# A change to a kernel

A Trainium2 kernel in Tile for eight cores. Each change is traced through the code before it is run; then its result is given, and at the end why.

## The inputs

From the reference program:

~~~python
D_MODEL = 1024
BATCH = 1
SEQ = 512
DEPTH = 1
D_FOURIER = D_MODEL // 2
FOURIER_GROUPS = 4
D_SSM = D_MODEL // 2
SSM_GROUP = 16
SSM_GROUPS = D_SSM // SSM_GROUP
SSM_STATE = 64
N_DIRECTIONS = 2
DT_MIN = 1e-3
DT_MAX = 1e-1
N_BRANCHES = 2
D_IN = D_FOURIER + D_SSM + N_BRANCHES * D_MODEL
N_EXPERTS = 16
D_EXPERT = 2816
EC_CAPACITY = 2
PLE_DIM = 256
RMS_EPS = 1e-6
kernel_name = 'hybrid_fourier_s5_expert_choice_block'
_drawn_inputs = setup_float32
def setup_float32(seed: int = 0) -> dict:
    key = jax.random.key(0)
    ks = jax.random.split(key, 24)
    def nrm(k, shape, scale):
        return jax.random.normal(k, shape, jnp.float32) * scale
    L = DEPTH
    G, N = SSM_GROUPS, SSM_STATE
    return {
        'x': nrm(ks[0], (BATCH, SEQ, D_MODEL), 1.0),
        'p': nrm(ks[1], (DEPTH, BATCH, SEQ, PLE_DIM), 1.0),
        'g_mix': 1.0 + nrm(ks[2], (L, D_MODEL), 0.01),
        'w_in': nrm(ks[3], (L, D_MODEL, D_IN), D_MODEL ** -0.5),
        'w_fourier': nrm(ks[4], (L, D_FOURIER, D_MODEL), D_FOURIER ** -0.5),
        'ssm_a_re': -0.5 + nrm(ks[5], (L, N_DIRECTIONS, G, N), 0.01),
        'ssm_a_im': math.pi * jnp.arange(N, dtype=jnp.float32) + nrm(ks[6], (L, N_DIRECTIONS, G, N), 0.01),
        'ssm_log_dt': jax.random.uniform(ks[7], (L, N_DIRECTIONS, G), jnp.float32,
                                         math.log(DT_MIN), math.log(DT_MAX)),
        'ssm_b_re': nrm(ks[8], (L, N_DIRECTIONS, G, N, SSM_GROUP), (2 * SSM_GROUP) ** -0.5),
        'ssm_b_im': nrm(ks[9], (L, N_DIRECTIONS, G, N, SSM_GROUP), (2 * SSM_GROUP) ** -0.5),
        'ssm_c_re': nrm(ks[10], (L, N_DIRECTIONS, G, SSM_GROUP, N), SSM_STATE ** -0.5),
        'ssm_c_im': nrm(ks[11], (L, N_DIRECTIONS, G, SSM_GROUP, N), SSM_STATE ** -0.5),
        'ssm_d': nrm(ks[12], (L, D_SSM), 1.0),
        'w_glu': nrm(ks[13], (L, D_SSM, 2 * D_MODEL), D_SSM ** -0.5),
        'w_out': nrm(ks[14], (L, D_MODEL, D_MODEL), D_MODEL ** -0.5),
        'g_ffn': 1.0 + nrm(ks[15], (L, D_MODEL), 0.01),
        'w_router': nrm(ks[16], (L, D_MODEL, N_EXPERTS), D_MODEL ** -0.5),
        'w_exp_gate': nrm(ks[17], (L, N_EXPERTS, D_MODEL, D_EXPERT), D_MODEL ** -0.5),
        'w_exp_up': nrm(ks[18], (L, N_EXPERTS, D_MODEL, D_EXPERT), D_MODEL ** -0.5),
        'w_exp_down': nrm(ks[19], (L, N_EXPERTS, D_EXPERT, D_MODEL), D_EXPERT ** -0.5),
        'g_ple': 1.0 + nrm(ks[20], (L, D_MODEL), 0.01),
        'w_ple_gate': nrm(ks[21], (L, D_MODEL, D_MODEL), D_MODEL ** -0.5),
        'w_ple_proj': nrm(ks[22], (L, PLE_DIM, D_MODEL), PLE_DIM ** -0.5),
        'g_final': 1.0 + nrm(ks[23], (D_MODEL,), 0.01),
    }
def setup_float32(seed=0):
    import zlib
    import numpy as np
    out = dict(_drawn_inputs(seed))
    spreads = {}
    factors = {'g_mix': 7.202,
     'ssm_a_re': 27.376,
     'ssm_b_re': 3.505,
     'ssm_b_im': 3.344,
     'ssm_c_re': 3.53,
     'ssm_c_im': 3.298,
     'g_ffn': 6.582,
     'g_ple': 64.0,
     'g_final': 33.876,
     'w_ple_gate': 3.059}
    for name, (base, spread) in spreads.items():
        noise = np.random.default_rng([zlib.crc32(name.encode()), seed]).standard_normal(out[name].shape)
        drawn = base * np.exp(spread * noise) if base else spread * noise
        out[name] = __import__('jax').numpy.asarray(drawn.astype(out[name].dtype))
    for name, factor in factors.items():
        out[name] = (out[name] * factor).astype(out[name].dtype)
    return out
def setup_inputs():
    return {k: jnp.asarray(v).astype(jnp.bfloat16) for k, v in setup_float32(0).items()}
~~~

## The kernel

This version passes the check below. Parts that the changes do not touch are left out, as marked.

~~~python
import numpy as np
from concourse import mybir
import concourse.bass as bass
BF = mybir.dt.bfloat16
F32 = mybir.dt.float32
F16 = mybir.dt.float16
A = mybir.AluOpType
AF = mybir.ActivationFunctionType
AX = mybir.AxisListType
ET = mybir.EngineType
R8 = ("core_a", "core_b", "hbm")
GROUPS = [list(range(8))]
EPS = 1e-6
NW = 21
NX = 7
_dbg = lambda *a: None
MAGIC = 12582912.0
TWOPI = 6.283185
TINY = 1e-37
def input_shard_spec():
    return {
        "x": (None, R8, None),
        "w_fourier": (None, None, R8),
        "ssm_a_re": (None, None, R8, None),
        "ssm_a_im": (None, None, R8, None),
        "ssm_log_dt": (None, None, R8),
        "ssm_b_re": (None, None, R8, None, None),
        "ssm_b_im": (None, None, R8, None, None),
        "ssm_c_re": (None, None, R8, None, None),
        "ssm_c_im": (None, None, R8, None, None),
        "ssm_d": (None, R8),
        "w_out": (None, None, R8),
        "g_ffn": (None, R8),
        "w_router": (None, R8, None),
        "w_exp_gate": (None, R8, None, None),
        "w_exp_up": (None, R8, None, None),
        "w_exp_down": (None, R8, None, None),
        "w_ple_gate": (None, None, R8),
        "w_ple_proj": (None, None, R8),
        "g_final": (R8,),
    }
def _dft_tables():
    t = np.arange(512)
    ang = 2 * np.pi * ((t[:, None] * t[None, :]) % 512) / 512
    cs = (np.cos(ang) / np.sqrt(512)).reshape(4, 128, 512).transpose(1, 0, 2)
    ns = (-np.sin(ang) / np.sqrt(512)).reshape(4, 128, 512).transpose(1, 0, 2)
    seq = np.stack([cs, ns], axis=1)
    c = np.arange(128)
    angc = 2 * np.pi * ((c[:, None] * c[None, :]) % 128) / 128
    cc, sc = np.cos(angc) / np.sqrt(128), np.sin(angc) / np.sqrt(128)
    ch = np.stack([np.concatenate([cc[:, 64 * h:64 * h + 64], sc[:, 64 * h:64 * h + 64]], axis=1) for h in range(2)])
    return seq.astype(np.float16), ch.astype(np.float16)
def kernel(tc, ins, outs):
    nc = tc.nc
    V, S, P, T = nc.vector, nc.scalar, nc.gpsimd, nc.tensor
    ld = nc.sync.dma_start
    seq_np, ch_np = _dft_tables()
    seq_dram = nc.inline_tensor(seq_np, name="dft_seq")
    ch_dram = nc.inline_tensor(ch_np, name="dft_ch")
    own_np = np.zeros((8, 32), np.float32)
    for r in range(8):
        own_np[r, 2 * r] = 1.0
        own_np[r, 16 + 2 * r + 1] = 1.0
    own_dram = nc.inline_tensor(own_np, name="own_sel")
    pid = nc.sync.partition_id()
    sync_dep = mybir.DependencyInfo(mybir.DependencyClass.Sync, mybir.DependencyReason.DATA)
    stream = []
    def wload(out, in_):
        i = ld(out=out, in_=in_)
        if len(stream) >= 3:
            tc.add_manual_dep(i.ins, stream[-3].ins.name, sync_dep, reason="few weight loads in flight")
        stream.append(i)
    def exchange(out, in_, pattern, kind):
        with tc.collective(replica_groups=GROUPS, shared_outs=[out], sems=1) as cc:
            (recv,) = cc.sems
            cc.remote_dma_broadcast_einops(out, in_, remote_sem=recv, **{kind: pattern})
            cc.wait_inc(recv, 16, acquire=[out])
    def exchanges(outs_, parts):
        with tc.collective(replica_groups=GROUPS, shared_outs=list(outs_), sems=len(outs_)) as cc:
            for out, sem, (in_, pattern, kind) in zip(outs_, cc.sems, parts):
                cc.remote_dma_broadcast_einops(out, in_, remote_sem=sem, **{kind: pattern})
            for out, sem in zip(outs_, cc.sems):
                cc.wait_inc(sem, 16, acquire=[out])
    def tt(eng, out, a, b, op=A.mult):
        return eng.tensor_tensor(out=out, in0=a, in1=b, op=op)
    from contextlib import ExitStack
    with ExitStack() as ctx:
        ctx.enter_context(tc.manual_schedule(engines={ET.SP, ET.PE, ET.DVE, ET.Activation}))
        cst = ctx.enter_context(tc.sbuf_pool(name="cst", bufs=1, side="right"))
        wp = ctx.enter_context(tc.sbuf_pool(name="wp", bufs=NW, side="right"))
        pp = ctx.enter_context(tc.psum_pool(name="pp", bufs=6))
        yp = ctx.enter_context(tc.psum_pool(name="yp", bufs=2))
        fctx = ExitStack()
        fp = fctx.enter_context(tc.sbuf_pool(name="fp", bufs=1, side="left"))
        s1 = ExitStack()
        sb = s1.enter_context(tc.sbuf_pool(name="s1", bufs=1, side="left"))
        def ps(name, shape, dt=F32):
            return pp.tile(shape, dt, name=name, tag="ps")
        x_sb = sb.tile([64, 1024], BF, name="x_sb")
        ld(out=x_sb[:], in_=ins["x"][0])
        ldt = sb.tile([128, 8], BF, name="ldt")
        ld(out=ldt[:], in_=ins["ssm_log_dt"][0].rearrange("d g -> (d g)").partition_broadcast(128))
        pa = sb.tile([128, 2, 8], BF, name="pa")
        for q, nm in enumerate(("ssm_a_re", "ssm_a_im")):
            for h in range(2):
                ld(out=pa[64 * h:64 * h + 64, q, :], in_=ins[nm][0].rearrange("d g n -> n (d g)"))
        gmix = sb.tile([128, 8], BF, name="gmix")
# ... lines 108 to 116 left out
        def load_chunk(i):
            kind, e, j = order[i]
            t = (wp if i % (NW + NX) < NW else wx2[0]).tile([128, 2048], BF, name="wc%d" % i, tag="wc")
            if kind == "d":
                v = t[:].rearrange("p (t n) -> p t n", t=2)
                for q in range(2):
                    wload(v[:, q, :], ins["w_exp_down"][0, e, 256 * j + 128 * q:256 * j + 128 * q + 128, :])
            else:
                v = t[:].rearrange("p (s n) -> p s n", s=8)
                src = ins["w_exp_gate" if kind == "g" else "w_exp_up"][0, e].rearrange("(s p) f -> p s f", p=128)
                for q in range(2):
                    wload(v[:, 4 * q:4 * q + 4, :], src[:, 4 * q:4 * q + 4, 256 * j:256 * j + 256])
            chunks[order[i]] = v
        wi = ins["w_in"][0].rearrange("(k p) n -> p k n", p=128)
        wus = sb.tile([128, 8, 64], BF, name="wus")
        ld(out=wus[:], in_=wi[:, :, bass.ds(pid * 64 + 512, 64)])
        bX = sb.tile([128, 8, 16], BF, name="bX")
        bY = sb.tile([128, 8, 16], BF, name="bY")
        cX = sb.tile([64, 2, 2, 64], BF, name="cX")
        cY = sb.tile([64, 2, 2, 64], BF, name="cY")
# ... lines 137 to 140 left out
        wuf = sb.tile([128, 8, 128], BF, name="wuf")
# ... lines 142 to 145 left out
        dvec = sb.tile([128, 64], BF, name="dvec")
        ld(out=dvec[:], in_=ins["ssm_d"][0].partition_broadcast(128))
        chm = sb.tile([128, 128], F16, name="chm")
        ld(out=chm[:], in_=ch_dram[bass.ds(pid % 2, 1), :, :].rearrange("a p n -> p (a n)"))
        seqm = sb.tile([128, 2, 4, 512], F16, name="seqm")
        for q in range(2):
            ld(out=seqm[:, q], in_=seq_dram[:, q, :, :])
        wg = sb.tile([128, 8, 2, 128], BF, name="wg")
        ld(out=wg[:, :, 0, :], in_=wi[:, :, bass.ds(pid * 128 + 1024, 128)])
        ld(out=wg[:, :, 1, :], in_=wi[:, :, bass.ds(pid * 128 + 2048, 128)])
        wfo = fp.tile([64, 8, 128], BF, name="wfo")
        ld(out=wfo[:], in_=ins["w_fourier"][0].rearrange("(r p) n -> p r n", p=64))
        wgl = fp.tile([64, 8, 2, 128], BF, name="wgl")
        for h in range(2):
            ld(out=wgl[:, :, h, :], in_=ins["w_glu"][0].rearrange("(r p) n -> p r n", p=64)[:, :, bass.ds(pid * 128 + 1024 * h, 128)])
        gffn = fp.tile([128, 1], BF, name="gffn")
        ld(out=gffn[:], in_=ins["g_ffn"][0].rearrange("(p o) -> p o", o=1))
        wr = fp.tile([128, 16], BF, name="wr")
        ld(out=wr[:], in_=ins["w_router"][0])
        own = fp.tile([128, 2, 16], F32, name="own")
        ld(out=own[:], in_=own_dram[bass.ds(pid, 1), :].rearrange("a (e x) -> (a e x)", e=2).partition_broadcast(128))
        woc = fp.tile([128, 8, 128], BF, name="woc")
# ... lines 168 to 170 left out
        wple = cst.tile([128, 8, 128], BF, name="wple")
        ld(out=wple[:], in_=ins["w_ple_gate"][0].rearrange("(r p) n -> p r n", p=128))
        wprj = cst.tile([128, 2, 128], BF, name="wprj")
        ld(out=wprj[:], in_=ins["w_ple_proj"][0].rearrange("(k p) n -> p k n", p=128))
        p_sb = cst.tile([128, 4, 256], BF, name="p_sb")
        ld(out=p_sb[:], in_=ins["p"][0, 0].rearrange("(k p) n -> p k n", p=128))
        gple = cst.tile([128, 8], BF, name="gple")
        ld(out=gple[:], in_=ins["g_ple"][0].rearrange("(r p) -> p r", p=128))
        gfin = cst.tile([128, 128], BF, name="gfin")
# ... lines 180 to 182 left out
        idf = cst.tile([128, 128], F32, name="idf")
        P.memset(idf[:], 0.0)
        P.affine_select(out=idf[:], in_=idf[:], pattern=[[-1, 128]], compare_op=A.not_equal, fill=1.0, base=0, channel_multiplier=1)
        idb = cst.tile([128, 128], BF, name="idb")
        P.tensor_copy(out=idb[:], in_=idf[:])
        idh = cst.tile([128, 128], F16, name="idh")
        P.tensor_copy(out=idh[:], in_=idf[:])
        mhalf = cst.tile([128, 8], F32, name="mhalf")
        V.memset(mhalf[:], -0.5)
        ones = cst.tile([128, 1], F32, name="ones")
        V.memset(ones[:], 1.0)
        sgn = sb.tile([128, 2], F32, name="sgn")
# ... lines 195 to 197 left out
        hpi = sb.tile([128, 1], F32, name="hpi")
        V.memset(hpi[:], float(np.pi / 2))
        iota = sb.tile([128, 64], F32, name="iota")
        P.iota(iota[:], pattern=[[1, 64]], base=0, channel_multiplier=0, allow_small_or_imprecise_dtypes=True)
        iot = cst.tile([128, 64], F16, name="iot")
        P.iota(iot[:], pattern=[[1, 64]], base=0, channel_multiplier=0, allow_small_or_imprecise_dtypes=True)
        wf = sb.tile([128, 8, 17, 16], F16, name="wf")
        bpad = sb.tile([128, 8, 240], F16, name="bpad")
        selu = sb.tile([64, 4, 240], F16, name="selu")
        warm = cst.tile([1, 8], F32, name="warm")
        mg = sb.tile([128, 9, 8], F32, name="mg")
# ... lines 209 to 211 left out
        sqa = sb.tile([64, 512], F32, name="sqa", tag="tA")
        sqb = sb.tile([64, 512], F32, name="sqb", tag="tB")
        ssa = sb.tile([64, 1], F32, name="ssa")
        ssb = sb.tile([64, 1], F32, name="ssb")
        S.activation(out=sqa[:], in_=x_sb[:, 0:512], func=AF.Square, accum_out=ssa[:])
        V.scalar_tensor_tensor(out=sqb[:], in0=x_sb[:, 512:1024], scalar=1.0, in1=x_sb[:, 512:1024], op0=A.mult, op1=A.mult, accum_out=ssb[:])
        rs0 = sb.tile([64, 1], F32, name="rs0")
# ... lines 219 to 226 left out
        def busy(n, rhs):
            w = ps("ps_w", [128, 512])
            for _ in range(n):
                T.matmul(w[:], idh[:], rhs, start=True, stop=True)
        def small(name, k=1):
            if name not in sm:
                sm[name] = sb.tile([128, 8] if k == 1 else [128, k, 8], F32, name="s_" + name)
            return sm[name]
        dt = small("dt")
        S.activation(out=dt[:], in_=ldt[:], func=AF.Exp)
        dg = sb.tile([64, 3, 64], F32, name="dg", tag="tG")
        dgb = sb.tile([64, 2, 64], BF, name="dgb")
# ... lines 239 to 241 left out
        xT = sb.tile([128, 8, 64], BF, name="xT", tag="tE")
# ... lines 243 to 256 left out
        def neg_frac(out, tmp, turns):
            V.tensor_scalar(out=tmp, in0=turns, scalar1=MAGIC, scalar2=None, op0=A.add)
            V.scalar_tensor_tensor(out=out, in0=tmp, scalar=MAGIC, in1=turns, op0=A.subtract, op1=A.subtract)
# ... lines 260 to 264 left out
        hmine = sb.tile([128, 8, 64], F16, name="hmine", tag="tF")
        tt(V, hmine[:], ps_h[:], gmix[:].unsqueeze(2).to_broadcast([128, 8, 64]))
        hT = sb.tile([128, 8, 512], F16, name="hT")
        Xc = fp.tile([128, 8, 64], BF, name="Xc")
# ... lines 269 to 284 left out
        cosT, sinT = sb.tile([128, 8, 64], F32, name="cosT"), sb.tile([128, 8, 64], F32, name="sinT")
        tb64, tm64 = sb.tile([128, 8, 64], F32, name="tb64", tag="tC"), sb.tile([128, 8, 64], F32, name="tm64", tag="tD")
# ... lines 287 to 307 left out
        V.tensor_scalar(out=cimS[:], in0=cim[:], scalar1=sgn[:, 1:2], scalar2=None, op0=A.mult)
        bc = lambda t: t[:].unsqueeze(2).to_broadcast([128, 8, 16])
        B1 = sb.tile([128, 8, 16], F32, name="B1")
        B2 = sb.tile([128, 8, 16], F32, name="B2")
        g1 = sb.tile([128, 8, 16], F32, name="g1")
        g2 = sb.tile([128, 8, 16], F32, name="g2")
# ... lines 314 to 319 left out
        vn = sb.tile([128, 8, 128], F16, name="vn")
        ta = [sb.tile([128, 4, 9, 16], F32, name="ta0"), None]
        ta[1] = ta[0]
        tbs = [sb.tile([128, 4, 9, 16], F32, name="tb%d" % d) for d in range(2)]
        def outer(eng, out, pw, d, n, vec):
            a = pw[:, :, 4 * d:4 * d + 4].rearrange("p t g -> p g t").unsqueeze(3).to_broadcast([128, 4, n, 16])
            b = vec[:, 4 * d:4 * d + 4, :].unsqueeze(2).to_broadcast([128, 4, n, 16])
            tt(eng, out, a, b)
        ws = sb.tile([128, 8, 128], F16, name="ws")
        wsx = sb.tile([128, 8, 128], F16, name="wsx")
# ... lines 330 to 358 left out
        C1 = sb.tile([128, 8, 16], F32, name="C1")
        C2 = sb.tile([128, 8, 16], F32, name="C2")
# ... lines 361 to 367 left out
        us = sb.tile([64, 512], F16, name="us", tag="tG")
# ... lines 369 to 376 left out
        U = sb.tile([128, 4, 64], F16, name="U")
# ... lines 378 to 383 left out
                T.matmul(pst[:, c, :], w[:, c, :], rhs, start=True, stop=True)
        ps_uf = ps("ps_uf", [128, 512])
        for k in range(8):
            T.matmul(ps_uf[:], wuf[:, k, :], hT[:, k, :], start=(k == 0), stop=(k == 7))
        outer(V, ta[1][:], pr[:, sls[1], :], 1, 9, C1)
        tt(V, dsts[1], ta[1][:], tbs[1][:], A.add)
        decay = sb.tile([128, 8, 64], F32, name="decay")
        V.tensor_copy(out=decay[:], in_=mg[:, 8, :].unsqueeze(2).to_broadcast([128, 8, 64]))
        V.memset(decay[:, :, 0:1], 0.0)
        uf = sb.tile([128, 512], F16, name="uf")
        S.copy(out=uf[:], in_=ps_uf[:])
        st1 = sb.tile([128, 8, 64], F32, name="st1", tag="tA")
        st2 = sb.tile([128, 8, 64], F32, name="st2", tag="tB")
        tt(V, st1[:], ps_s[:], cosT[:])
        tt(V, st2[:], ps_sx[:], sinT[:])
        tt(V, st1[:], st1[:], st2[:], A.add)
        diagD = sb.tile([128, 4, 8, 16], F16, name="diagD")
        pin = tt(P, diagD[:], idh[:].rearrange("p (j i) -> p j i", j=8).unsqueeze(1).to_broadcast([128, 4, 8, 16]),
           dvec[:].rearrange("p (g i) -> p g i", g=4).unsqueeze(2).to_broadcast([128, 4, 8, 16]))
        tc.keep_in_program_order(pin)
        zz = sb.tile([128, 2, 8, 64], F16, name="zz", tag="tD")
        zc, zs = zz[:, 0], zz[:, 1]
        P.memset(zz[:, :, 0:4, 0:1], 0.0)
        P.memset(zz[:, :, 4:8, 63:64], 0.0)
        ps_t = ps("ps_t", [128, 4, 128])
        for g in range(4):
            for i, (d, jp) in enumerate([(d, jp) for d in range(2) for jp in range(8)]):
                T.matmul(ps_t[:, g, :], bpad[:, 4 * d + g, 112 - 16 * jp:240 - 16 * jp],
                         wf[:, 4 * d + g, 8 - jp:16 - jp, :].rearrange("p t o -> p (t o)"), start=(i == 0), stop=(i == 15))
        ps_ab = ps("ps_ab", [128, 4, 128])
        for t in range(4):
            T.matmul(ps_ab[:, t, :], uf[:, 128 * t:128 * t + 128], chm[:], start=True, stop=True)
        rsc = sb.tile([128, 8, 64], F32, name="rsc", tag="tC")
        V.tensor_tensor_scan(out=rsc[:].rearrange("p c m -> p (c m)"), data0=decay[:].rearrange("p c m -> p (c m)"),
                             data1=st1[:].rearrange("p c m -> p (c m)"), initial=0.0, op0=A.mult, op1=A.add)
        wx = sb.tile([128, 8, 9, 16], F16, name="wx")
        tt(P, zs[:, 0:4, 1:64], rsc[:, 0:4, 0:63], sinT[:, 0:4, 0:63])
        tt(V, zc[:, 0:4, 1:64], rsc[:, 0:4, 0:63], cosT[:, 0:4, 0:63])
        tt(V, zc[:, 4:8, 0:63], rsc[:, 4:8, 62::-1], cosT[:, 4:8, 62::-1])
        tt(V, zs[:, 4:8, 0:63], rsc[:, 4:8, 62::-1], sinT[:, 4:8, 62::-1])
        S.activation(out=warm[:, 1:2], in_=mhalf[0:1, 0:1], func=AF.Gelu_apprx_tanh)
        for d in range(2):
            S.copy(out=wx[0:64, 4 * d:4 * d + 4], in_=dsts[d][64:128])
            V.tensor_scalar(out=wx[64:128, 4 * d:4 * d + 4], in0=dsts[d][0:64], scalar1=-1.0, scalar2=None, op0=A.mult)
        ab = sb.tile([128, 4, 128], F16, name="ab")
        toep = sb.tile([128, 4, 128], F16, name="toep", tag="tF")
        S.copy(out=toep[:], in_=ps_t[:])
        S.copy(out=ab[:], in_=ps_ab[:])
        ps_yy = ps("ps_yy", [64, 4, 128])
        for g in range(4):
            T.matmul(ps_yy[:, g, :], U[:, g, :], diagD[:, g].rearrange("p j i -> p (j i)"), start=True, stop=False)
            T.matmul(ps_yy[:, g, :], U[:, g, :], toep[:, g, :], start=False, stop=False)
            for d in range(2):
                c = 4 * d + g
                lo = 9 if d == 0 else 0
                T.matmul(ps_yy[:, g, :], zc[:, c, :], wf[:, c, lo:lo + 8, :].rearrange("p t o -> p (t o)"), start=False, stop=False)
                lo = 1 if d == 0 else 0
                T.matmul(ps_yy[:, g, :], zs[:, c, :], wx[:, c, lo:lo + 8, :].rearrange("p t o -> p (t o)"), start=False, stop=(d == 1))
        ygh = sb.tile([64, 8, 64], F16, name="ygh", tag="tE")
        S.activation(out=ygh[:].rearrange("m j (g o) -> m g j o", g=4), in_=ps_yy[:].rearrange("m g (j o) -> m g j o", j=8), func=AF.Gelu_apprx_tanh)
        ps_f = ps("ps_f", [64, 512])
        for i in range(8):
            q, t = i // 4, i % 4
            T.matmul(ps_f[:], ab[:, t, 64 * q:64 * q + 64], seqm[:, q, t, :], start=(i == 0), stop=(i == 7))
        fmine = fp.tile([64, 512], F16, name="fmine")
        gmine = fp.tile([64, 512], F16, name="gmine")
        FT = fp.tile([64, 8, 512], F16, name="FT")
        GT = fp.tile([64, 8, 512], F16, name="GT")
        ps_g = ps("ps_g", [64, 8, 64], F16)
        def fg():
            V.tensor_copy(out=fmine[:, 0:256], in_=ps_f[:, 0:256])
            S.copy(out=fmine[:, 256:512], in_=ps_f[:, 256:512])
            yield fmine[:], "R p f -> S p R f", "repeat"
            for j in range(8):
                T.transpose(ps_g[:, j, :], ygh[:, j, :], idh[0:64, 0:64])
            gv = gmine[:].rearrange("p (m j) -> p j m", j=8)
            V.tensor_copy(out=gv[:, 0:4], in_=ps_g[:, 0:4])
            S.copy(out=gv[:, 4:8], in_=ps_g[:, 4:8])
            yield gmine[:], "R p f -> S p R f", "repeat"
        exchanges([FT[:], GT[:]], fg())
        ths = []
        for q in range(2):
            ps_gt = ps("ps_gate%d" % q, [128, 512])
            for k in range(8):
                T.matmul(ps_gt[:], wg[:, k, q, :], hT[:, k, :], start=(k == 0), stop=(k == 7))
            tg = fp.tile([128, 512], F32, name="tg%d" % q)
            S.activation(out=tg[:], in_=ps_gt[:], func=AF.Tanh, scale=0.5)
            ths.append(tg)
        s1.close()
        sb = fctx.enter_context(tc.sbuf_pool(name="s2", bufs=1, reuse_waits="tile", side="left"))
        wx2[0] = ctx.enter_context(tc.sbuf_pool(name="wx2", bufs=NX, reuse_waits="tile", side="right"))
        for i in range(NW, NW + NX):
            load_chunk(i)
        gf32 = fp.tile([128, 1], F32, name="gf32")
        V.tensor_copy(out=gf32[:], in_=gffn[:])
        gwr = fp.tile([128, 16], F32, name="gwr")
        V.tensor_scalar(out=gwr[:], in0=wr[:], scalar1=gf32[:, 0:1], scalar2=None, op0=A.mult)
        ties = sb.tile([128, 896], BF, name="ties")
        gh = sb.tile([128, 512], F32, name="gh")
        V.tensor_scalar(out=gh[:], in0=ths[1][:], scalar1=0.5, scalar2=0.5, op0=A.mult, op1=A.add)
        ps_yf = ps("ps_yf", [128, 512])
        for r in range(8):
            T.matmul(ps_yf[:], wfo[:, r, :], FT[:, r, :], start=(r == 0), stop=(r == 7))
        mf = sb.tile([128, 512], F32, name="mf")
        V.scalar_tensor_tensor(out=mf[:], in0=ths[0][:], scalar=1.0, in1=ps_yf[:], op0=A.add, op1=A.mult)
        MT = [sb.tile([128, 8, 256], F16, name="M%d" % h) for h in range(2)]
        def mparts():
            for h in range(2):
                c = slice(256 * h, 256 * h + 256)
                ps_gv = ps("ps_gv%d" % h, [128, 2, 256])
                for q in (1, 0):
                    for r in range(8):
                        T.matmul(ps_gv[:, q, :], wgl[:, r, q, :], GT[:, r, c], start=(r == 0), stop=(r == 7))
                tgg = sb.tile([128, 256], F32, name="tgg%d" % h)
                S.activation(out=tgg[:], in_=ps_gv[:, 1, :], func=AF.Tanh, scale=0.5)
                V.scalar_tensor_tensor(out=tgg[:], in0=tgg[:], scalar=1.0, in1=gh[:, c], op0=A.add, op1=A.mult)
                tt(V, tgg[:], tgg[:], ps_gv[:, 0, :])
                mT = sb.tile([128, 256], F16, name="mT%d" % h)
                tt(V, mT[:], tgg[:], mf[:, c], A.add)
                yield mT[:], "R p f -> S p R f", "repeat"
        exchanges([M[:] for M in MT], mparts())
        S.activation(out=warm[:, 2:3], in_=mhalf[0:1, 0:1], func=AF.Exp)
        P.memset(ties[:], -TINY)
        P.affine_select(out=ties[:], in_=ties[:], pattern=[[-1, 896]], compare_op=A.is_gt, fill=0.0, base=384, channel_multiplier=1)
        x1T = cst.tile([128, 512], F32, name="x1T")
        sq1 = sb.tile([128, 512], F32, name="sq1")
        x1g = sb.tile([128, 512], BF, name="x1g")
        ps_l = ps("ps_l", [128, 4, 17])
        x1r = sb.tile([128, 4, 128], BF, name="x1r")
        ps_x1r = ps("ps_x1r", [128, 4, 128], BF)
        lgp = sb.tile([128, 68], F32, name="lgp")
        LG = sb.tile([128, 8, 68], F32, name="LG")
        H = sb.tile([128, 4, 8, 128], BF, name="H")
        def lparts():
            for h in range(2):
                c = slice(256 * h, 256 * h + 256)
                ps_x = ps("ps_x%d" % h, [128, 256])
                for r in range(8):
                    T.matmul(ps_x[:], woc[:, r, :], MT[h][:, r, :], start=(r == 0), stop=(r == 7))
                V.scalar_tensor_tensor(out=x1T[:, c], in0=ps_x[:], scalar=0.5, in1=Xc[:].rearrange("p r f -> p (r f)")[:, c], op0=A.mult, op1=A.add)
                S.activation(out=sq1[:, c], in_=x1T[:, c], func=AF.Square)
                V.tensor_scalar(out=x1g[:, c], in0=x1T[:, c], scalar1=gf32[:, 0:1], scalar2=None, op0=A.mult)
                for t in (2 * h, 2 * h + 1):
                    T.matmul(ps_l[:, t, 0:16], x1T[:, 128 * t:128 * t + 128], gwr[:], start=True, stop=True)
                for t in (2 * h, 2 * h + 1):
                    T.transpose(ps_x1r[:, t, :], x1g[:, 128 * t:128 * t + 128], idb[:])
                for t in (2 * h, 2 * h + 1):
                    T.matmul(ps_l[:, t, 16:17], sq1[:, 128 * t:128 * t + 128], ones[:], start=True, stop=True)
            V.tensor_copy(out=lgp[:], in_=ps_l[:].rearrange("p t e -> p (t e)"))
            yield lgp[:], "R p f -> S p R f", "repeat"
            S.copy(out=x1r[:], in_=ps_x1r[:])
            yield x1r[:], "R p t c -> S p t R c", "repeat"
        exchanges([LG[:], H[:]], lparts())
        lgs = sb.tile([128, 4, 17], F32, name="lgs")
        V.tensor_reduce(out=lgs[:].rearrange("p t e -> p (t e)"), in_=LG[:].rearrange("p r f -> p f r"), axis=AX.X, op=A.add)
        rs1 = sb.tile([128, 4], F32, name="rs1")
        V.tensor_scalar(out=rs1[:], in0=lgs[:, :, 16], scalar1=1.0 / 1024, scalar2=EPS, op0=A.mult, op1=A.add)
        P.tensor_tensor(out=rs1[:], in0=rs1[:], in1=mhalf[:, 0:4], op=A.pow)
        nmx = sb.tile([128, 4], F32, name="nmx")
        V.tensor_reduce(out=nmx[:], in_=lgs[:, :, 0:16], axis=AX.X, op=A.max)
        lg = sb.tile([128, 4, 16], F32, name="lg")
        tt(V, lg[:], lgs[:, :, 0:16], nmx[:].unsqueeze(2).to_broadcast([128, 4, 16]), A.subtract)
        tt(V, lg[:], lg[:], rs1[:].unsqueeze(2).to_broadcast([128, 4, 16]))
        ex = sb.tile([128, 4, 16], F32, name="ex")
        S.activation(out=ex[:], in_=lg[:], func=AF.Exp)
        S.activation(out=warm[:, 3:4], in_=mhalf[0:1, 0:1], func=AF.Silu)
        sme = sb.tile([128, 4], F32, name="sme")
        V.tensor_reduce(out=sme[:], in_=ex[:], axis=AX.X, op=A.add)
        V.reciprocal(out=sme[:], in_=sme[:])
        exo = sb.tile([128, 4, 2, 16], F32, name="exo")
        tt(V, exo[:], ex[:].unsqueeze(2).to_broadcast([128, 4, 2, 16]), own[:].unsqueeze(1).to_broadcast([128, 4, 2, 16]))
        aff = sb.tile([128, 4, 2], F32, name="aff")
        V.tensor_reduce(out=aff[:], in_=exo[:], axis=AX.X, op=A.add)
        tt(V, aff[:], aff[:], sme[:].unsqueeze(2).to_broadcast([128, 4, 2]))
        _dbg(nc, "aff", aff[:])
        affb = sb.tile([128, 2, 4, 128], F32, name="affb")
        V.tensor_copy(out=affb[:, 0], in_=aff[:, :, 0].unsqueeze(2).to_broadcast([128, 4, 128]))
        S.copy(out=affb[:, 1], in_=aff[:, :, 1].unsqueeze(2).to_broadcast([128, 4, 128]))
        rank = sb.tile([128, 4, 2], F32, name="rank")
        jk = sb.tile([128, 512], BF, name="jk")
        for e in range(2):
            ps_b = ps("ps_b%d" % e, [128, 512])
            for t in range(4):
                T.transpose(ps_b[:, 128 * t:128 * t + 128], affb[:, e, t, :], idf[:])
            for t in range(4):
                V.scalar_tensor_tensor(out=jk[:], in0=ps_b[:], scalar=aff[:, t, e:e + 1], in1=ties[:, 384 - 128 * t:896 - 128 * t],
                                       op0=A.subtract, op1=A.is_gt, accum_out=rank[:, t, e:e + 1])
        _dbg(nc, "rank", rank[:])
        Pm = sb.tile([128, 4, 2, 64], BF, name="Pm")
        for t in range(4):
            for e in range(2):
                V.tensor_scalar(out=Pm[:, t, e, :], in0=iot[:], scalar1=rank[:, t, e:e + 1], scalar2=rs1[:, t:t + 1], op0=A.is_equal, op1=A.mult)
        rkh = sb.tile([128, 4, 2], F16, name="rkh")
        V.tensor_copy(out=rkh[:], in_=rank[:])
        xgT = cst.tile([128, 8, 128], BF, name="xgT")
        for h in range(2):
            ps_xg = ps("ps_xg%d" % h, [128, 4, 128])
            for s in range(4):
                for t in range(4):
                    T.matmul(ps_xg[:, s, :], H[:, t, 4 * h + s, :], Pm[:, t, :, :].rearrange("p e c -> p (e c)"), start=(t == 0), stop=(t == 3))
            if h == 0:
                S.copy(out=xgT[:, 0:4, :], in_=ps_xg[:])
            else:
                V.tensor_copy(out=xgT[:, 4:8, :], in_=ps_xg[:])
        RK = cst.tile([16, 512], F16, name="RK")
        val = cst.tile([128, 1], F32, name="val")
        x1row = cst.tile([128, 4, 128], F32, name="x1row")
        def late():
            ps_rr = ps("ps_rr", [2, 4, 128], F16)
            for t in range(4):
                T.transpose(ps_rr[:, t, :], rkh[:, t, :], idh[:])
            rrow = sb.tile([2, 512], F16, name="rrow")
            S.copy(out=rrow[:], in_=ps_rr[:].rearrange("p r f -> p (r f)"))
            exchange(RK[:], rrow[:], "R p f -> S (R p) f", "repeat")
            P1 = sb.tile([128, 4, 2, 64], F16, name="P1")
            tt(V, P1[:].rearrange("p t e c -> p (t e) c"), iot[:].unsqueeze(1).to_broadcast([128, 8, 64]),
               rkh[:].rearrange("p t e -> p (t e)").unsqueeze(2).to_broadcast([128, 8, 64]), A.is_equal)
            affh = sb.tile([128, 4, 2], F16, name="affh")
            V.tensor_copy(out=affh[:], in_=aff[:])
            ps_vl = ps("ps_vl", [128, 2])
            for t in range(4):
                T.matmul(ps_vl[:], P1[:, t, :, :].rearrange("p e c -> p (e c)"), affh[:, t, :], start=(t == 0), stop=(t == 3))
            V.tensor_copy(out=val[0:64], in_=ps_vl[0:64, 0:1])
            V.tensor_copy(out=val[64:128], in_=ps_vl[64:128, 1:2])
            ps_xr = ps("ps_xr", [128, 4, 128])
            for t in range(4):
                T.transpose(ps_xr[:, t, :], x1T[:, 128 * t:128 * t + 128], idf[:])
            V.tensor_copy(out=x1row[:], in_=ps_xr[:])
        bctx = ExitStack()
        late()
        fctx.close()
        eb = bctx.enter_context(tc.sbuf_pool(name="eb", bufs=1, side="left"))
        e3 = bctx.enter_context(tc.sbuf_pool(name="e3", bufs=3, side="left"))
        nxt = [NW + NX]
        def advance():
            if nxt[0] < len(order):
                load_chunk(nxt[0])
                nxt[0] += 1
        selr = eb.tile([16, 8, 2, 64], F16, name="selr")
        P.memset(selr[:], 1.0)
        P.affine_select(out=selr[:], in_=selr[:], pattern=[[-2, 8], [-1, 2], [0, 64]], compare_op=A.is_equal, fill=0.0, base=0, channel_multiplier=1)
        pio = eb.tile([128, 1], F32, name="pio")
        for h in range(2):
            P.iota(pio[64 * h:64 * h + 64], pattern=[[0, 1]], base=0, channel_multiplier=1, allow_small_or_imprecise_dtypes=True)
        wpg = eb.tile([128, 8, 128], F16, name="wpg")
        tt(P, wpg[:], wple[:], gple[:].unsqueeze(2).to_broadcast([128, 8, 128]))
        Pall = eb.tile([128, 8, 512], BF, name="Pall")
        pT = eb.tile([128, 2, 512], BF, name="pT")
        eh = eb.tile([128, 4, 128], F32, name="eh")
        def side(j):
            if j < 8:
                ps_d = ps("ps_d%d" % j, [128, 512])
                T.matmul(ps_d[:], selr[:, j, :, :].rearrange("p e c -> p (e c)"), RK[:], start=True, stop=True)
                V.tensor_scalar(out=Pall[:, j, :], in0=ps_d[:], scalar1=pio[:, 0:1], scalar2=None, op0=A.is_equal)
            elif j < 10:
                k = j - 8
                ps_p = ps("ps_p%d" % k, [128, 512], BF)
                for t in range(4):
                    T.transpose(ps_p[:, 128 * t:128 * t + 128], p_sb[:, t, 128 * k:128 * k + 128], idb[:])
                V.tensor_copy(out=pT[:, k, :], in_=ps_p[:])
            else:
                ps_e = ps("ps_e", [128, 4, 128])
                for t in range(4):
                    for k in range(2):
                        T.matmul(ps_e[:, t, :], pT[:, k, 128 * t:128 * t + 128], wprj[:, k, :], start=(k == 0), stop=(k == 1))
                V.tensor_scalar(out=eh[:], in0=ps_e[:], scalar1=0.5, scalar2=None, op0=A.mult)
        ps_y = [yp.tile([128, 512], F32, name="ps_y%d" % n, tag="y%d" % n, bufs=1) for n in range(2)]
        Y = eb.tile([128, 1024], BF, name="Y")
        for e in range(2):
            hid = eb.tile([128, 22, 64], BF, name="hid%d" % e)
            xs = slice(64 * e, 64 * e + 64)
            for j in range(11):
                cg, cu = chunks.pop(("g", e, j)), chunks.pop(("u", e, j))
                ps_gu = ps("ps_gu%d_%d" % (e, j), [128, 2, 2, 64])
                for q, c in enumerate((cg, cu)):
                    for f in range(2):
                        for s in range(8):
                            T.matmul(ps_gu[:, q, f, :], c[:, s, 128 * f:128 * f + 128], xgT[:, s, xs], start=(s == 0), stop=(s == 7))
                advance()
                advance()
                sg = e3.tile([128, 2, 64], F32, name="sg")
                S.activation(out=sg[:], in_=ps_gu[:, 0], func=AF.Silu)
                V.tensor_tensor(out=hid[:, 2 * j:2 * j + 2, :], in0=sg[:], in1=ps_gu[:, 1], op=A.mult)
            for j in range(11):
                cd = chunks.pop(("d", e, j))
                for q in range(2):
                    f = 2 * j + q
                    for n in range(2):
                        T.matmul(ps_y[n][xs, :], hid[:, f, :], cd[:, q, 512 * n:512 * n + 512], start=(f == 0), stop=(f == 21))
                advance()
                if e == 0:
                    side(j)
            V.tensor_scalar(out=Y[xs, 0:512], in0=ps_y[0][xs, :], scalar1=val[xs, 0:1], scalar2=None, op0=A.mult)
            S.mul(out=Y[xs, 512:1024], in_=ps_y[1][xs, :], mul=val[xs, 0:1])
            if e == 1:
                S.activation(out=warm[:, 4:5], in_=mhalf[0:1, 0:1], func=AF.Tanh)
        busy(8, Pall[:, 0, :])
        Yc = eb.tile([128, 8, 128], BF, name="Yc")
        exchange(Yc[:], Y[:].rearrange("p (s c) -> p s c", s=8), "R p S c -> S p R c", "rearrange")
        XA = [eb.tile([128, 8, 256], F16, name="XA%d" % h) for h in range(2)]
        SS2 = eb.tile([128, 8, 4], F32, name="SS2")
        ps_xr2 = ps("ps_xr2", [128, 4, 128])
        ps_q2 = ps("ps_q2", [128, 4])
        def xparts():
            sq = []
            for h in range(2):
                c = slice(256 * h, 256 * h + 256)
                ps_x2 = ps("ps_x2%d" % h, [128, 256])
                for r in range(8):
                    T.matmul(ps_x2[:], Yc[:, r, :], Pall[:, r, c], start=(r == 0), stop=(r == 7))
                x2T = eb.tile([128, 256], F16, name="x2T%d" % h)
                tt(V, x2T[:], ps_x2[:], x1T[:, c], A.add)
                q = eb.tile([128, 256], F32, name="sqT%d" % h)
                S.activation(out=q[:], in_=x2T[:], func=AF.Square)
                sq.append(q)
                yield x2T[:], "R p f -> S p R f", "repeat"
            for t in range(4):
                T.matmul(ps_q2[:, t:t + 1], sq[t // 2][:, 128 * (t % 2):128 * (t % 2) + 128], ones[:], start=True, stop=True)
            ss2 = eb.tile([128, 4], F32, name="ss2")
            V.tensor_copy(out=ss2[:], in_=ps_q2[:])
            yield ss2[:], "R p f -> S p R f", "repeat"
            for t in range(4):
                for r in range(8):
                    T.matmul(ps_xr2[:, t, :], Pall[:, r, 128 * t:128 * t + 128], Yc[:, r, :], start=(r == 0), stop=(r == 7))
        xp = xparts()
        exchanges([XA[0][:], XA[1][:], SS2[:]], xp)
        next(xp, None)
        r2 = eb.tile([128, 4], F32, name="r2")
        V.tensor_reduce(out=r2[:], in_=SS2[:].rearrange("p r t -> p t r"), axis=AX.X, op=A.add)
        V.tensor_scalar(out=r2[:], in0=r2[:], scalar1=1.0 / 256, scalar2=4 * EPS, op0=A.mult, op1=A.add)
        for h in range(2):
            P.tensor_tensor(out=r2[:, 2 * h:2 * h + 2], in0=r2[:, 2 * h:2 * h + 2], in1=mhalf[:, 0:2], op=A.pow)
        x2r = eb.tile([128, 4, 128], F32, name="x2r")
        tt(V, x2r[:], ps_xr2[:], x1row[:], A.add)
        tt(V, x2r[:], x2r[:], eh[:], A.add)
        ps_gp = [ps("ps_gp%d" % h, [128, 2, 128]) for h in range(2)]
        vs, x3s, msgs, ss3s = ([eb.tile(sh, d, name="%s%d" % (n, h)) for h in range(2)] for n, sh, d in
                               (("v", [128, 2, 128], F32), ("x3", [128, 2, 128], F32), ("msg", [128, 2, 130], BF), ("ss3", [128, 2], F32)))
        sq3 = eb.tile([128, 128], F32, name="sq3")
        XF = [eb.tile([128, 2, 8, 130], BF, name="XF%d" % h) for h in range(2)]
        for h in range(2):
            for i in range(2):
                for r in range(8):
                    T.matmul(ps_gp[h][:, i, :], XA[h][:, r, 128 * i:128 * i + 128], wpg[:, r, :], start=(r == 0), stop=(r == 7))
                S.activation(out=vs[h][:, i, :], in_=ps_gp[h][:, i, :], func=AF.Tanh, scale=r2[:, 2 * h + i:2 * h + i + 1])
        def oparts():
            for h in range(2):
                tl = slice(2 * h, 2 * h + 2)
                tt(V, vs[h][:], vs[h][:], eh[:, tl, :])
                tt(V, x3s[h][:], vs[h][:], x2r[:, tl, :], A.add)
                for i in range(2):
                    S.activation(out=sq3[:], in_=x3s[h][:, i, :], func=AF.Square, accum_out=ss3s[h][:, i:i + 1])
                tt(V, msgs[h][:, :, 0:128], x3s[h][:], gfin[:].unsqueeze(1).to_broadcast([128, 2, 128]))
                V.tensor_copy(out=msgs[h][:, :, 128], in_=ss3s[h][:])
                tt(V, msgs[h][:, :, 129], ss3s[h][:], msgs[h][:, :, 128], A.subtract)
                yield msgs[h][:], "R p t c -> S p t R c", "repeat"
        exchanges([X[:] for X in XF], oparts())
        for h in range(2):
            r3 = eb.tile([128, 2], F32, name="r3%d" % h)
            V.tensor_reduce(out=r3[:], in_=XF[h][:, :, :, 128:130], axis=AX.XY, op=A.add)
            V.tensor_scalar(out=r3[:], in0=r3[:], scalar1=1.0 / 1024, scalar2=EPS, op0=A.mult, op1=A.add)
            P.tensor_tensor(out=r3[:], in0=r3[:], in1=mhalf[:, 0:2], op=A.pow)
            o = eb.tile([128, 2, 8, 128], BF, name="o%d" % h)
            for i in range(2):
                V.tensor_scalar(out=o[:, i, 0:5], in0=XF[h][:, i, 0:5, 0:128], scalar1=r3[:, i:i + 1], scalar2=None, op0=A.mult)
                S.mul(out=o[:, i, 5:8], in_=XF[h][:, i, 5:8, 0:128], mul=r3[:, i:i + 1])
                t = 2 * h + i
                ld(out=outs[0][0, 128 * t:128 * t + 128, :], in_=o[:, i].rearrange("p r c -> p (r c)"))
        bctx.close()
~~~

## The check

Each version is built for the chip and then run in the instruction-level simulator with its race detector on. The run must end, and the outputs must be finite and agree with the reference within bounds. A version can fail by a data race, a semaphore race, a deadlock, NaN or inf, wrong values, a read of memory that it has not written, or a refusal by the build. The simulator fills memory that was never written with NaN and refuses most reads of bytes that still belong to an earlier tile. Tile gives a tile its slot at its first write; tiles of one tag take their slots in the order in which the code first writes them, while other ready work may be reordered; a deadlock over slots is found when the kernel is built. The race detector takes semaphore waits and drains, with what follows from them, as order. Queue order serves between TensorE's matmuls and transposes, except in the row-tile case below; on another engine it does not order a compute instruction's write after an earlier compute instruction's read, whatever the distance. It also counts as data races, when nothing orders them, two engines on one PSUM bank and 32-partition quadrant, reads included; two matmuls from different row tiles of one tiling mode into one bank and quadrant; and two Pool instructions in which different Q7 cores both read or both write the same 16 partitions, the cores being counted from each operand's start partition. A wait on an engine's compute instruction covers its earlier compute instructions. Most reads of SBUF or PSUM bytes last written under another tensor's name are refused, padding included.

## Change 1, to the kernel above

~~~diff
--- before.py
+++ after.py
@@ -12,8 +12,7 @@
 GROUPS = [list(range(8))]
 EPS = 1e-6
 NW = 21
-NX = 7
-_dbg = lambda *a: None
+NX = 9
 MAGIC = 12582912.0
 TWOPI = 6.283185
 TINY = 1e-37
@@ -471,6 +470,7 @@
             ths.append(tg)
         s1.close()
         sb = fctx.enter_context(tc.sbuf_pool(name="s2", bufs=1, reuse_waits="tile", side="left"))
+        lt = ctx.enter_context(tc.sbuf_pool(name="lt", bufs=1, reuse_waits="tile", side="right"))
         wx2[0] = ctx.enter_context(tc.sbuf_pool(name="wx2", bufs=NX, reuse_waits="tile", side="right"))
         for i in range(NW, NW + NX):
             load_chunk(i)
@@ -505,7 +505,7 @@
         S.activation(out=warm[:, 2:3], in_=mhalf[0:1, 0:1], func=AF.Exp)
         P.memset(ties[:], -TINY)
         P.affine_select(out=ties[:], in_=ties[:], pattern=[[-1, 896]], compare_op=A.is_gt, fill=0.0, base=384, channel_multiplier=1)
-        x1T = cst.tile([128, 512], F32, name="x1T")
+        x1T = lt.tile([128, 512], F32, name="x1T")
         sq1 = sb.tile([128, 512], F32, name="sq1")
         x1g = sb.tile([128, 512], BF, name="x1g")
         ps_l = ps("ps_l", [128, 4, 17])
@@ -552,10 +552,9 @@
         V.reciprocal(out=sme[:], in_=sme[:])
         exo = sb.tile([128, 4, 2, 16], F32, name="exo")
         tt(V, exo[:], ex[:].unsqueeze(2).to_broadcast([128, 4, 2, 16]), own[:].unsqueeze(1).to_broadcast([128, 4, 2, 16]))
-        aff = sb.tile([128, 4, 2], F32, name="aff")
+        aff = lt.tile([128, 4, 2], F32, name="aff")
         V.tensor_reduce(out=aff[:], in_=exo[:], axis=AX.X, op=A.add)
         tt(V, aff[:], aff[:], sme[:].unsqueeze(2).to_broadcast([128, 4, 2]))
-        _dbg(nc, "aff", aff[:])
         affb = sb.tile([128, 2, 4, 128], F32, name="affb")
         V.tensor_copy(out=affb[:, 0], in_=aff[:, :, 0].unsqueeze(2).to_broadcast([128, 4, 128]))
         S.copy(out=affb[:, 1], in_=aff[:, :, 1].unsqueeze(2).to_broadcast([128, 4, 128]))
@@ -568,14 +567,13 @@
             for t in range(4):
                 V.scalar_tensor_tensor(out=jk[:], in0=ps_b[:], scalar=aff[:, t, e:e + 1], in1=ties[:, 384 - 128 * t:896 - 128 * t],
                                        op0=A.subtract, op1=A.is_gt, accum_out=rank[:, t, e:e + 1])
-        _dbg(nc, "rank", rank[:])
         Pm = sb.tile([128, 4, 2, 64], BF, name="Pm")
         for t in range(4):
             for e in range(2):
                 V.tensor_scalar(out=Pm[:, t, e, :], in0=iot[:], scalar1=rank[:, t, e:e + 1], scalar2=rs1[:, t:t + 1], op0=A.is_equal, op1=A.mult)
-        rkh = sb.tile([128, 4, 2], F16, name="rkh")
+        rkh = lt.tile([128, 4, 2], F16, name="rkh")
         V.tensor_copy(out=rkh[:], in_=rank[:])
-        xgT = cst.tile([128, 8, 128], BF, name="xgT")
+        xgT = lt.tile([128, 8, 128], BF, name="xgT")
         for h in range(2):
             ps_xg = ps("ps_xg%d" % h, [128, 4, 128])
             for s in range(4):
@@ -585,20 +583,20 @@
                 S.copy(out=xgT[:, 0:4, :], in_=ps_xg[:])
             else:
                 V.tensor_copy(out=xgT[:, 4:8, :], in_=ps_xg[:])
-        RK = cst.tile([16, 512], F16, name="RK")
-        val = cst.tile([128, 1], F32, name="val")
-        x1row = cst.tile([128, 4, 128], F32, name="x1row")
+        RK = lt.tile([16, 512], F16, name="RK")
+        val = lt.tile([128, 1], F32, name="val")
+        x1row = lt.tile([128, 4, 128], F32, name="x1row")
         def late():
             ps_rr = ps("ps_rr", [2, 4, 128], F16)
             for t in range(4):
                 T.transpose(ps_rr[:, t, :], rkh[:, t, :], idh[:])
-            rrow = sb.tile([2, 512], F16, name="rrow")
+            rrow = lt.tile([2, 512], F16, name="rrow")
             S.copy(out=rrow[:], in_=ps_rr[:].rearrange("p r f -> p (r f)"))
             exchange(RK[:], rrow[:], "R p f -> S (R p) f", "repeat")
-            P1 = sb.tile([128, 4, 2, 64], F16, name="P1")
+            P1 = lt.tile([128, 4, 2, 64], F16, name="P1")
             tt(V, P1[:].rearrange("p t e c -> p (t e) c"), iot[:].unsqueeze(1).to_broadcast([128, 8, 64]),
                rkh[:].rearrange("p t e -> p (t e)").unsqueeze(2).to_broadcast([128, 8, 64]), A.is_equal)
-            affh = sb.tile([128, 4, 2], F16, name="affh")
+            affh = lt.tile([128, 4, 2], F16, name="affh")
             V.tensor_copy(out=affh[:], in_=aff[:])
             ps_vl = ps("ps_vl", [128, 2])
             for t in range(4):
@@ -610,7 +608,6 @@
                 T.transpose(ps_xr[:, t, :], x1T[:, 128 * t:128 * t + 128], idf[:])
             V.tensor_copy(out=x1row[:], in_=ps_xr[:])
         bctx = ExitStack()
-        late()
         fctx.close()
         eb = bctx.enter_context(tc.sbuf_pool(name="eb", bufs=1, side="left"))
         e3 = bctx.enter_context(tc.sbuf_pool(name="e3", bufs=3, side="left"))
@@ -664,6 +661,8 @@
                 sg = e3.tile([128, 2, 64], F32, name="sg")
                 S.activation(out=sg[:], in_=ps_gu[:, 0], func=AF.Silu)
                 V.tensor_tensor(out=hid[:, 2 * j:2 * j + 2, :], in0=sg[:], in1=ps_gu[:, 1], op=A.mult)
+                if e == 0 and j == 3:
+                    late()
             for j in range(11):
                 cd = chunks.pop(("d", e, j))
                 for q in range(2):
~~~

### Trace

1. The diff, hunk by hunk.
 - Constants: `NX` goes from 7 to 9 and `_dbg` is deleted.
 - New pool `lt`: bufs=1, right side, `reuse_waits="tile"`, opened between s2 and `wx2`.
 - `x1T` moves from `cst` to `lt`.
 - `aff` moves from s2 to `lt`; one `_dbg` call is removed.
 - The other `_dbg` call is removed; `rkh` moves from s2 to `lt` and `xgT` from `cst` to `lt`.
 - `RK`, `val`, `x1row` move from `cst` to `lt`; `rrow`, `P1`, `affh` move from s2 to `lt`.
 - The call `late()` before `fctx.close()` goes, and `late()` is called in the expert loop at `e == 0 and j == 3`.

2. `NX` and the chunk rotation. `t = (wp if i % (NW + NX) < NW else wx2[0])` now has period 30. Chunks 0..20 go to `wp`, 21..29 to `wx2`, 30..50 to `wp`, 51..59 to `wx2`, 60..65 to `wp`; there are 2·33 = 66 chunks. The prefill `range(NW, NW + NX)` loads 21..29, and `nxt = [NW + NX]` starts at 30, so none is skipped or doubled. Does each load replace a chunk already consumed? Chunk 30 is the 22nd `wp` tile, so it takes the slot of chunk 0. Chunk 50 takes that of 20, 51 that of 21, 59 that of 29 (nine slots), 60 that of 30. In every case it is i−30. The loop pops two chunks, then calls `advance()` twice; each down trip pops one and advances once. The lines that build `order` are left out; if it lists chunks in pop order, load i follows the matmuls on i−30. First trip: pops 0 and 1, loads 30 and 31. Middle trip, e=0, first down: pops 22, loads 52. Last load: 65, after 35 is popped in e=1. After that `advance()` does nothing, and 30 chunks are left resident. No load waits for a chunk consumed later than its own place in the code. The chain `stream[-3]` reaches only backwards. No slot cycle arises.

3. Space: two more chunk tiles are 8192 bytes per partition, near the limit, so a sum in bytes with tiles padded to 32.
 - `cst` as printed: wple 2048, wprj 512, p_sb 2048, gple 32, gfin 256, idf 512, idb 256, idh 256, mhalf 32, ones 32, iot 128, warm 32 = 6144.
 - `lt`: x1T 2048, aff 32, rkh 32, xgT 2048, RK 1024, val 32, x1row 2048, rrow 1024, P1 1024, affh 32 = 9344.
 - `wp` 21·4096 = 86016; `wx2` 9·4096 = 36864. Right side: 138368.
 - `fp`: wfo 2048, wgl 4096, gffn 32, wr 32, own 128, woc 2048, Xc 1024, fmine and gmine 2048, FT and GT 16384, two tg 4096, gf32 32, gwr 64 = 32032.
 - s2: ties 1792, gh 2048, mf 2048, MT 8192, tgg 2048, mT 1024, sq1 2048, x1g 1024, x1r 1024, lgp 288, LG 2176, H 8192, lgs 288, rs1, nmx and sme 96, lg and ex 512, exo 512, affb 4096, rank 32, jk 1024, Pm 1024 = 39488.
 - Total 138368 + 32032 + 39488 = 209888.
 
 The Trainium skill's SBUF page gives about 208 KiB usable on trn2; about 2,900 bytes remain. The unseen lines near `cst` and `fp` are short holes (three lines each at 168 and 180) and could hold another tile, which cannot be settled here. On the printed lines it fits.

4. Space in the other phases. With s1 open, `lt` is not open yet and `cst` has lost 7200 bytes, so that phase only shrinks. In the expert phase `eb` sums to about 61984 and `e3` to 1536, together 63520, under the 71520 of fp plus s2. Both phases fit.

5. Pool nesting. `lt` is entered in `ctx` on the right after `wp`, and `wx2` after it on the same side. `fctx` holds only left pools, and `fctx.close()` frees fp and s2 while `lt` stays. The right stack closes in reverse with `ctx`. Nothing is popped out of order.

6. What does `late()` read after `fctx.close()`? `rkh[:, t, :]`, `aff[:]`, `x1T[:, ...]` are all in `lt` now; `idh`, `iot`, `idf` in `cst`. It writes `rrow`, `P1`, `affh`, `RK`, `val`, `x1row`, all in `lt`, and PSUM through `ps`. No `sb.tile` remains in its body. `rank`, still in s2, is last read by `V.tensor_copy(out=rkh[:], in_=rank[:])`, before the close; `Pm` and `H` are last read by the `ps_xg` matmuls, also before it. So nothing reaches a closed pool.

7. Are all bytes in `lt` written under their names before being read? The pool overlays old s1 bytes, unlike `cst`. `x1T` is written in two 256-column halves, each before its readers; `aff` and `rkh` are written whole; `xgT` 0:4 and 4:8; `val` 0:64 and 64:128; `RK` gets 8 senders × 2 rows = 16 rows by 512; `x1row`, `rrow`, `P1`, `affh` whole. Each first write waits for the s1 tile that owned those bytes, as Tile derives. No uncovered byte is found.

8. Does a peer write `RK` while s1 bytes are still in use here? `exchange` names `shared_outs=[out]`, and a collective has ready signals for which its peers wait. Moreover, each sender reaches `rrow` only after the `LG`/`H` exchanges, which need this core's data from after its s1 work. The s1 reads of all engines need not be covered by that alone, but the ready signal stands on the slot of `RK`. The same form serves `MT` and `LG` over s1 bytes, by the same waits. No unordered write is seen.

9. Order of `late()` against its consumers. `RK` is first read in `side(0)`, in the down loop of e=0, after all eleven gate trips; `late()` runs at j=3. `val` is first read after the down loop of e=0: `V.tensor_scalar(out=Y[xs, 0:512], ..., scalar1=val[xs, 0:1]`. `x1row` is read at `tt(V, x2r[:], ps_xr2[:], x1row[:], A.add)`. All are later in the code. It is called once, since `e == 0` guards it.

10. Could the new position deadlock? SP, PE, DVE and ACT keep code order. PE at j=3: `ps_gu0_3`, then transposes into `ps_rr`, matmuls into `ps_vl`, transposes into `ps_xr`, then `ps_gu0_4`. Inputs come from DVE work done earlier or just before (`P1`, `affh`). DVE: hid j=3, P1, affh, two val copies, x1row; on PE each waits only for items earlier than `ps_gu0_4`, and hid also waits for the Silu of j=3. ACT: Silu j=3, then the `rrow` copy, needing only `ps_rr`. The SP loads before it, 36 and 37, need chunks 6 and 7, consumed at j=3 ahead of `late()`. The exchange needs the same point on eight identical cores; nothing before that point waits for `RK`. The six `ps` slots are freed by readers that follow directly. No cycle.

11. PSUM conflicts: `ps_rr`, `ps_vl`, `ps_xr` and `ps_gu` are separate live tiles, each with its own bank, and `ps_y` lies in `yp`. ACT reads `ps_rr` while PE writes `ps_vl` in another bank. Operand partitions and dtypes of the moved instructions are unchanged, so legality is too. The copy on ACT between Silus yields no wrong table: the Trainium skill says copy is in every set.

12. `eb` now opens without `late()` in the closed pools, so its tiles wait for fewer accessors; since step 6 shows `late()` touches none of those bytes, none is missed. Both printed `_dbg` calls are gone with the definition.

13. Weighing. The riskiest new access is the remote write of `RK` in mid-expert loop; `shared_outs=[out]` with `cc.wait_inc(recv, 16, acquire=[out])` closes it, and `RK` in `lt` outlives `fctx`. The residual doubt is the roughly 2,900 bytes of space against unseen tiles. The forecast is a pass.

Verdict before the run: it passes the check (chance of passing: 82 in 100).

### Result

The version passed the check.

## Why change 1 passed

A near version was refused by the build:

~~~text
ValueError: Not enough space for pool "s1" with 79.15625 kb per partition, max_allocated=0 in MemoryType.SB. There was 77.4375 kb per partition left
Pool allocated at kernel.py:108
~~~

From that version to this one (the hunks that bear on the fault; one other is left out):

~~~diff
--- before.py
+++ after.py
@@ -471,4 +471,5 @@
         s1.close()
         sb = fctx.enter_context(tc.sbuf_pool(name="s2", bufs=1, reuse_waits="tile", side="left"))
+        lt = ctx.enter_context(tc.sbuf_pool(name="lt", bufs=1, reuse_waits="tile", side="right"))
         wx2[0] = ctx.enter_context(tc.sbuf_pool(name="wx2", bufs=NX, reuse_waits="tile", side="right"))
         for i in range(NW, NW + NX):
@@ -505,5 +506,5 @@
         P.memset(ties[:], -TINY)
         P.affine_select(out=ties[:], in_=ties[:], pattern=[[-1, 896]], compare_op=A.is_gt, fill=0.0, base=384, channel_multiplier=1)
-        x1T = cst.tile([128, 512], F32, name="x1T")
+        x1T = lt.tile([128, 512], F32, name="x1T")
         sq1 = sb.tile([128, 512], F32, name="sq1")
         x1g = sb.tile([128, 512], BF, name="x1g")
@@ -552,5 +553,5 @@
         exo = sb.tile([128, 4, 2, 16], F32, name="exo")
         tt(V, exo[:], ex[:].unsqueeze(2).to_broadcast([128, 4, 2, 16]), own[:].unsqueeze(1).to_broadcast([128, 4, 2, 16]))
-        aff = cst.tile([128, 4, 2], F32, name="aff")
+        aff = lt.tile([128, 4, 2], F32, name="aff")
         V.tensor_reduce(out=aff[:], in_=exo[:], axis=AX.X, op=A.add)
         tt(V, aff[:], aff[:], sme[:].unsqueeze(2).to_broadcast([128, 4, 2]))
@@ -571,7 +572,7 @@
             for e in range(2):
                 V.tensor_scalar(out=Pm[:, t, e, :], in0=iot[:], scalar1=rank[:, t, e:e + 1], scalar2=rs1[:, t:t + 1], op0=A.is_equal, op1=A.mult)
-        rkh = cst.tile([128, 4, 2], F16, name="rkh")
+        rkh = lt.tile([128, 4, 2], F16, name="rkh")
         V.tensor_copy(out=rkh[:], in_=rank[:])
-        xgT = cst.tile([128, 8, 128], BF, name="xgT")
+        xgT = lt.tile([128, 8, 128], BF, name="xgT")
         for h in range(2):
             ps_xg = ps("ps_xg%d" % h, [128, 4, 128])
@@ -583,18 +584,18 @@
             else:
                 V.tensor_copy(out=xgT[:, 4:8, :], in_=ps_xg[:])
-        RK = cst.tile([16, 512], F16, name="RK")
-        val = cst.tile([128, 1], F32, name="val")
-        x1row = cst.tile([128, 4, 128], F32, name="x1row")
+        RK = lt.tile([16, 512], F16, name="RK")
+        val = lt.tile([128, 1], F32, name="val")
+        x1row = lt.tile([128, 4, 128], F32, name="x1row")
         def late():
             ps_rr = ps("ps_rr", [2, 4, 128], F16)
             for t in range(4):
                 T.transpose(ps_rr[:, t, :], rkh[:, t, :], idh[:])
-            rrow = cst.tile([2, 512], F16, name="rrow")
+            rrow = lt.tile([2, 512], F16, name="rrow")
             S.copy(out=rrow[:], in_=ps_rr[:].rearrange("p r f -> p (r f)"))
             exchange(RK[:], rrow[:], "R p f -> S (R p) f", "repeat")
-            P1 = cst.tile([128, 4, 2, 64], F16, name="P1")
+            P1 = lt.tile([128, 4, 2, 64], F16, name="P1")
             tt(V, P1[:].rearrange("p t e c -> p (t e) c"), iot[:].unsqueeze(1).to_broadcast([128, 8, 64]),
                rkh[:].rearrange("p t e -> p (t e)").unsqueeze(2).to_broadcast([128, 8, 64]), A.is_equal)
-            affh = cst.tile([128, 4, 2], F16, name="affh")
+            affh = lt.tile([128, 4, 2], F16, name="affh")
             V.tensor_copy(out=affh[:], in_=aff[:])
             ps_vl = ps("ps_vl", [128, 2])
~~~

The place most likely to break was space. In the near version `aff`, `rkh`, `rrow`, `P1`, `affh` came from `cst`, beside `x1T`, `xgT`, `RK`, `val` and `x1row`. `cst` is open for the whole kernel, so it takes room while `s1` is open. The build refused that: `s1` needs 79.15625 KiB and 77.4375 were left, short by 1.71875 KiB, 1760 bytes.

Those ten tiles come to 9344 bytes, padded to 32. This version puts all of them in `lt`, opened by `lt = ctx.enter_context(tc.sbuf_pool(name="lt", bufs=1, reuse_waits="tile", side="right"))` after `s1.close()`. They then take no room while `s1` is open, so 9344 − 1760 = 7584 bytes remain in the first phase. The rule, from the message: a pool must fit beside every pool still open when it is placed.

`lt` belongs to `ctx`, not `fctx`, so `rkh`, `aff` and `x1T` outlive `fctx.close()` until `late()` reads them at `j == 3`. For `RK`, written by peers, `acquire=[out]` makes this core's later reads, first in `side(0)`, wait for the count of 16. The two extra `wx2` slots, 8192 bytes, are opened after `s1` as well and cannot burden it.

On a chip. No chip run of this version is shown, and a pass in the simulator leaves that open.

The trace in hindsight. The forecast was right. Steps 4 and 6 decided it: the `s1` phase loses 7200 bytes of `cst`, and every SBUF operand of `late()` sits in `lt` or `cst`. The near refusal shows that the `s1` phase was the one that did not fit in the near version; step 4 has the direction right, though the size of `s1` rests on left-out tiles. The roughly 2,900 bytes of step 3, which also leans on unseen lines, were enough room, as the pass shows. Step 2 took the order of chunks on an "if", since the lines building `order` are left out; step 8 rested partly on ready signals whose code is not printed. The pass closes both in the simulator.

To carry over. When tiles must outlive a phase pool, check which pools are open in every earlier phase: a long-lived pool opened after the largest phase closes costs that phase nothing, while the same tiles in a kernel-wide pool do.
